# A change to a kernel

A Trainium2 kernel in raw Bass. Each change is traced through the code before it is run; then its result is given, and at the end why.

## The inputs

From the reference program:

~~~python
D_MODEL = 1024
BATCH = 1
SEQ = 256
DEPTH = 2
N_MIXERS = 2
N_SB_LAYERS = (DEPTH + 1) // 2
N_MLA_LAYERS = DEPTH // 2
Q_BLOCK = 128
EPS = 1e-6
SB_HEADS = 16
SB_HEAD_DIM = D_MODEL // SB_HEADS
MLA_HEADS = 16
MLA_Q_LORA = 256
MLA_KV_LORA = 128
MLA_NOPE_DIM = 64
MLA_ROPE_DIM = 32
MLA_V_DIM = 64
ROPE_THETA = 10000.0
D_FF = 2816
FFN_RESIDUAL_WEIGHT = 0.5
N_NORMS_PER_LAYER = 6
N_A_LAYERS = DEPTH // 2
N_B_LAYERS = DEPTH - N_A_LAYERS
M_HEADS = 4
M_DV = D_MODEL // M_HEADS
M_DK = M_DV // 2
M_CHUNK = 64
GATE_CAP = 15.0
M_QK_W = M_HEADS * M_DK
M_V_W = M_HEADS * M_DV
M_IN_COLS = 2 * M_QK_W + 2 * M_V_W + 2 * M_HEADS
M_SPLITS = [M_QK_W, 2 * M_QK_W, 2 * M_QK_W + M_V_W, 2 * M_QK_W + 2 * M_V_W, 2 * M_QK_W + 2 * M_V_W + M_HEADS]
A_HEAD_DIM = 64
A_Q_HEADS = D_MODEL // A_HEAD_DIM
A_KV_HEADS = 4
A_GROUP = A_Q_HEADS // A_KV_HEADS
WINDOW = 128
ROPE_DIM = A_HEAD_DIM // 4
ROPE_THETA_2 = 500000.0
D_FF_2 = 4 * D_MODEL
PLE_DIM = 256
LN_EPS = 1e-5
def setup_inputs(seed=0):
    out = dict(first_inputs(seed))
    for name, value in second_inputs(seed + 1).items():
        if name != "x":
            out[name + "_2"] = value
    return out
def setup_inputs(seed=0):
    import zlib
    import numpy as np
    out = dict(_drawn_inputs(seed))
    spreads = {}
    factors = {'a_b_igate_2': 64.0,
     'a_head_norm_g_2': 36.907,
     'kv_b_2': 8.0,
     'b_b_q_2': 50.167,
     'b_sinks_2': 8.0,
     'b_b_o_2': 4.262,
     'ple_b_gate_2': 8.0}
    for name, (base, spread) in spreads.items():
        noise = np.random.default_rng([zlib.crc32(name.encode()), seed]).standard_normal(out[name].shape)
        drawn = base * np.exp(spread * noise) if base else spread * noise
        out[name] = __import__('jax').numpy.asarray(drawn.astype(out[name].dtype))
    for name, factor in factors.items():
        out[name] = (out[name] * factor).astype(out[name].dtype)
    return out
~~~

## The kernel

This version passes the check below. Parts that the changes do not touch are left out, as marked.

~~~python
from contextlib import ExitStack
import numpy as np
import concourse.bass as bass
from concourse import mybir
F32 = mybir.dt.float32
F32R = mybir.dt.float32r
I32 = mybir.dt.int32
ALU = mybir.AluOpType
ACT = mybir.ActivationFunctionType
AX = mybir.AxisListType
P = 128
S = 256
T = S // P
D = 1024
KD = D // P
BANK = 512
RAW = 2
RING = 4
UNIT = 2048
GW = 256
FF = 2816
FG = FF // GW
FF2 = 4096
MG = FF2 // GW
EPS = 1e-6
LN_EPS = 1e-5
HEADS = 16
# ... lines 28 to 30 left out
NG = 12 * KD + 3
# ... lines 32 to 61 left out
def build(nc, a, out):
    ctx = ExitStack()
    with ctx:
# ... lines 65 to 70 left out
        xT = sb("turned_halves", [P, 2, KD, S], F32R)
        xTh, xTl = xT[:, 0], xT[:, 1]
# ... lines 73 to 107 left out
        acc = ctx.enter_context(nc.psum_tensor("acc", [P, T, D], F32))
# ... lines 109 to 135 left out
        mix_high = sem("mixed_turned_high")
        mix_kept = sem("mixed_turned_kept")
        turned = sem("turned")
        turned_high = sem("turned_high_ready")
        turned_kept = sem("turned_kept")
# ... lines 141 to 167 left out
        def col_units(w):
            return w.rearrange("(k p) (g n) -> g p k n", p=P, n=GW)
# ... lines 170 to 205 left out
        def ring(tensor, u):
            if tensor is raw:
# ... lines 208 to 236 left out
        def column_half(c):
            return slice(c * BANK, (c + 1) * BANK)
# ... lines 239 to 304 left out
        def sb_out(j, r=slice(0, S)):
            if j < 6:
                return hTh[:, j // 2, j % 2, r], hTl[:, j // 2, j % 2, r]
            return xTh[:, j, r], xTl[:, j, r]
        def sb_rows(n):
            return wk[:, n, :] if n < 2 else acc[:, n % 2, BANK:D]
        def rope(E, order, rows, sin, cos, n, at, tiles=range(T)):
# ... lines 312 to 317 left out
            for t in tiles:
                c = cos[:, t, :].unsqueeze(1).broadcast_to([P, heads, n])
                s_ = sin[:, t, :].unsqueeze(1).broadcast_to([P, heads, n])
                for dst, src, by in ((0, x1, c), (1, x2, s_), (2, x2, c), (3, x1, s_)):
                    last = E.tensor_tensor(prods[dst][:, t], src[:, t], by, ALU.mult)
                    if not (t == tiles[-1] and dst == 3):
                        order.count(last)
            order.link(last)
            for t in tiles:
                last = E.tensor_tensor(x1[:, t], prods[0][:, t], prods[1][:, t], ALU.subtract)
                order.count(last)
                last = E.tensor_tensor(x2[:, t], prods[2][:, t], prods[3][:, t], ALU.add)
# ... lines 330 to 338 left out
        def _(sp):
            def load(u, src, k, n):
                if u == 0:
                    return
                if raw_before[u] is not None:
# ... lines 344 to 349 left out
            def ffn(U, l, f):
                w_in, w_out = ffn_in[l][f], ffn_out[l][f]
                for r in range(FG):
                    gate, up, down = ffn_units(U, r)
                    load(gate, w_in[r], 8, GW)
                    load(up, w_in[FG + r], 8, GW)
# ... lines 356 to 358 left out
            def mlp(U, l):
                for r in range(MG):
                    load(mlp_up_unit(U, r), mlp_up[l][r], 8, GW)
# ... lines 362 to 365 left out
            def quarters(U, w, col=0, halves=2):
                w = quarter_units(w[:, col:col + halves * BANK])
# ... lines 368 to 375 left out
            def columns(U, w, col, n):
                w = col_units(w[:, col:col + n * GW])
                for j in range(n):
                    load(U + j, w[j], 8, GW)
# ... lines 380 to 384 left out
            for s, (name, U, n) in enumerate(plan):
                if name == "ffn":
                    ffn(U, n // 2, n % 2)
                if name == "sb":
# ... lines 389 to 391 left out
                    for j in range(4):
                        load(U + 4 + 2 * j, qk[j], 8, GW)
                        load(U + 5 + 2 * j, qk[4 + j], 8, GW)
# ... lines 395 to 434 left out
        def _(pool):
# ... lines 436 to 452 left out
            for col, theta, width in ((0, 10000.0, ROPE), (16, 500000.0, ROPE2)):
                for j, f in enumerate(inverse_frequencies(theta, width)):
                    ins = nc.gpsimd.memset(inv_freq[:, col + j:col + j + 1], float(f))
# ... lines 456 to 506 left out
                        else:
                            pool.wait_ge(x_ready, T * (s + 1))
                    v = VECTORS[n][0]
                    pool.dma_start(vec[:, n % 3, 0:v.shape[0]], v.partition_broadcast(P)).then_inc(vec_loaded[n % 3], 16)
                    sent[0] += 1
            order = Chain(pool, pool_order)
            sent, used = [0], 0
            for s, (name, U, n) in enumerate(plan):
                vectors(used + 3)
                if name == "mla":
                    mla_stage()
                if name == "mlstm":
                    mlstm_stage(s, used)
                if name == "swa":
                    swa_stage()
                    vectors(used + 5)
                used += VECTORS_USED[name]
        @block.tensor
        def _(pe):
            def wait_unit(u):
                pe.wait_ge(unit_ready, u + 1)
            def product(dst, left, right, first, last):
                (lh, ll), (rh, rl) = left, right
                nc.tensor.matmul(dst, lh, rh, start=first, stop=False)
                nc.tensor.matmul(dst, lh, rl, start=False, stop=False)
                return nc.tensor.matmul(dst, ll, rh, start=False, stop=last)
            fresh, mix_fresh = [None] * T, [None]
            def turn_half(name, c):
                for t in range(T):
                    pe.wait_ge(mixed, MIXED_AT[name] + T * c + t + 1)
                    for k in range(4 * c, 4 * c + 4):
                        at = (k % 2) * S + t * P
                        mm = nc.tensor.transpose(mix_bank(name, k // 2)[:, at:at + P], xn[:, t, k * P:(k + 1) * P],
                                                 ident[:, :])
                        if t == T - 1 and k % 2:
                            mm.then_inc(mix_turned, 1)
            def turn(m, src, ready, t, scaled=False, first_half=None):
                if first_half is None:
                    pe.wait_ge(*ready(t))
                else:
                    pe.wait_ge(x_half, first_half + t + 1)
                for k in range(KD):
                    if first_half is not None and k == KD // 2:
                        pe.wait_ge(*ready(t))
                    dst = wk[:, k // 2, t * S + (k % 2) * P:t * S + (k % 2 + 1) * P]
                    rows = (xn if scaled and t else src)[:, t, k * P:(k + 1) * P]
                    if scaled and t == 0:
                        mm = nc.tensor.matmul(dst, rows, scales[:, :], start=True, stop=True)
                    else:
                        mm = nc.tensor.transpose(dst, rows, ident[:, :])
# ... lines 557 to 569 stand in the diff
                for k in range(KD):
                    mm = product(wk[:, bank, h * S:(h + 1) * S], (wh[:, k, c], wl[:, k, c]),
                                 (xTh[:, k, :], xTl[:, k, :]), k == 0, k == KD - 1)
                return mm
            def group_up(u, bank):
                wait_unit(u)
                half_up(u, 0, bank)
                half_up(u, 1, bank).then_inc(unit_done, 1)
            def joined_half(u, h, bank):
                wh, wl = slot(whi, u, 8), slot(wlo, u, 8)
                c = slice(h * P, (h + 1) * P)
                both = wk[:, bank + h, :]
                for k in range(KD):
                    nc.tensor.matmul(both.rearrange("p (c s) -> p c s", c=2), wh[:, k, c], xT[:, :, k, :], start=k == 0, stop=False,
                                     skip_group_check=True)
                for k in range(KD):
                    mm = nc.tensor.matmul(both[:, 0:S], wl[:, k, c], xTh[:, k, :], start=False, stop=k == KD - 1,
                                          skip_group_check=True)
                return mm
            def group_joined(u, bank):
                wait_unit(u)
                joined_half(u, 0, bank)
# ... lines 592 to 604 stand in the diff
                    if t:
                        turn_second()
                    for j in range(2):
                        if t == 0:
                            if u + j:
                                wait_unit(u + j)
                            else:
                                pe.wait_ge(first_low, 1)
                        mm = part(j, t)
                        if t:
                            mm.then_inc(unit_done, 1)
            def turn_hidden(dst, rows):
                for k in range(2):
                    for t in range(T):
                        mm = nc.tensor.transpose(dst[:, k * S + t * P:k * S + (t + 1) * P], rows(k, t), ident[:, :])
                mm.then_inc(hidden_turned, 1)
            def down_tile(u, b, t, first, last):
                wh, wl = slot(whi, u, 2), slot(wlo, u, 2)
                r = slice(t * P, (t + 1) * P)
                for k, c in ((0, 0), (1, 0), (0, 1), (1, 1)) if last else ((0, 0), (0, 1), (1, 0), (1, 1)):
                    n = slice(c * BANK, (c + 1) * BANK)
                    mm = product(acc[:, t, n], (hTh[:, b, k, r], hTl[:, b, k, r]),
                                 (wh[:, k, n], wl[:, k, n]), first and k == 0, last and k == 1)
                    if last and (k, c) == (1, 0):
                        mm.then_inc(half_result, 1)
                return mm
            def group_down(u, b, first):
                wait_unit(u)
                for t in range(T):
                    mm = down_tile(u, b, t, first, False)
                mm.then_inc(unit_done, 1)
            def last_down(u, hidden, buffers, r, between):
                for t in range(T):
                    for j in range(2):
                        if t == 0:
                            pe.wait_ge(hidden_ready, hidden + j)
                            wait_unit(u + j)
                        mm = down_tile(u + j, (r + j) % buffers, t, False, j == 1)
                        if t == T - 1:
                            mm.then_inc(unit_done, 1)
                            if j == 0:
                                between()
                    if t == 0:
# ... lines 648 to 658 stand in the diff
                    u = U + 2 * c
                    if c == 0 and turn_second is not None:
                        open_rows(u, lambda j, t: row_tile(u + j, dst(t, 0), 4 * j, t, n), turn_second)
                    elif last and c == halves - 1:
                        for t in range(T):
                            for h in range(2):
                                if t == 0:
                                    wait_unit(u + h)
                                mm = row_tile(u + h, dst(t, c), 4 * h, t, n)
                                if t == T - 1:
                                    mm.then_inc(unit_done, 1)
                            if t == 0:
                                mm.then_inc(result, 1)
                    else:
                        for h in range(2):
                            wait_unit(u + h)
                            for t in range(T):
                                mm = row_tile(u + h, dst(t, c), 4 * h, t, n)
                            mm.then_inc(unit_done, 1)
            def out_product(U, name, o):
                mix_fresh[0] = o
                for c in range(2):
                    wait_unit(U + c)
                    if name == "mlstm" and c:
                        pe.wait_ge(ml["den_read"], 2)
                    for t in range(T):
                        mm = row_tile(U + c, acc[:, t, c * BANK:(c + 1) * BANK], 0, t, BANK)
                        if t == T - 1:
                            mm.then_inc(unit_done, 1)
                        if (c, t) == ((1, 0) if name == "mlstm" else (0, 1)):
                            turn_half(name, 1)
                for t in range(T):
                    for c in range(2):
                        if t == 0:
                            wait_unit(U + 2 + c)
                        mm = row_tile(U + 2 + c, acc[:, t, c * BANK:(c + 1) * BANK], 4, t, BANK)
                        if t == T - 1:
                            mm.then_inc(unit_done, 1)
                        elif c == 0:
                            mm.then_inc(half_result, 1)
                    if t == 0:
                        mm.then_inc(result, 1)
            def ffn(U, H, turn_second, between):
                def down(r):
                    pe.wait_ge(hidden_ready, H + r + 1)
                    group_down(ffn_units(U, r + 1)[2], r % 2, r == 0)
                open_rows(U, lambda j, t: group_rows(U + j, t, j * GW), turn_second)
                group_joined(U + 2, 0)
                pe.wait_ge(hidden_made, H + 1)
                turn_hidden(turned_hidden(1, 0), lambda k, t: hid[:, 0, t * GW + k * P:t * GW + (k + 1) * P])
# ... lines 709 to 721 left out
            def mlp(U, H, turn_second, n):
                open_rows(U, lambda j, t: group_rows(U + j, t, j * GW), turn_second)
# ... lines 724 to 726 left out
                for r in range(2):
                    turn_hidden(turned_hidden(2, r), lambda k, t: hid[:, t, r * GW + k * P:r * GW + (k + 1) * P])
# ... lines 729 to 748 left out
            def sb_stage(U, turn_second):
                row_product(U, lambda t, c: acc[:, t, c * BANK:(c + 1) * BANK], turn_second=turn_second)
                def group(n, half):
# ... lines 752 to 755 left out
                    wh, wl = slot(whi, U + 4 + n, 8), slot(wlo, U + 4 + n, 8)
                    c = slice(half * P, (half + 1) * P)
                    for k in range(KD):
                        mm = product(sb_rows(n)[:, half * S:(half + 1) * S], (wh[:, k, c], wl[:, k, c]),
                                     (xTh[:, k, :], xTl[:, k, :]), k == 0, k == KD - 1)
                    if half:
                        mm.then_inc(unit_done, 1)
                def out_tile(u, c, k0, t):
                    wait_unit(u)
                    wh, wl = slot(whi, u, 4), slot(wlo, u, 4)
                    for k in range(4):
                        mm = product(acc[:, t, c * BANK:(c + 1) * BANK], sb_out(k0 + k, slice(t * P, (t + 1) * P)),
                                     (wh[:, k, :], wl[:, k, :]), k0 + k == 0, k0 + k == KD - 1)
# ... lines 769 to 784 left out
                def tails(h):
                    pe.wait_ge(sbs["softplus_ready"], h + 1)
                    z = wk[:, h % 4, :]
                    for half in (sb_high, sb_low):
# ... lines 789 to 791 left out
                        mm = nc.tensor.matmul(z[:, 0:QB], sb_masks[:, 0, :], sp, start=False, stop=half is sb_low,
# ... lines 793 to 845 left out
            def attention(name, sm, scores, between, turn_late=None):
# ... lines 847 to 860 left out
                def values(h):
# ... lines 862 to 868 left out
                    c = slice(n * HD, (n + 1) * HD)
# ... lines 870 to 894 left out
            def mla_stage(U, turn_second):
# ... lines 896 to 910 left out
                def q_tile(u, t, dsts):
                    wait_unit(u)
                    wh, wl = slot(whi, u, 2), slot(wlo, u, 2)
                    r = slice(t * P, (t + 1) * P)
                    for k in range(2):
                        for c, dst in enumerate(dsts):
                            n = slice(c * BANK, (c + 1) * BANK)
                            mm = product(dst, (xTh[:, k, r], xTl[:, k, r]), (wh[:, k, n], wl[:, k, n]), k == 0, k == 1)
# ... lines 919 to 945 left out
                wh, wl = whi[:, u % RING, :], wlo[:, u % RING, :]
                for j in range(PAIRS):
                    f = 2 + j
                    fill_free(mla_s, f)
                    for e in range(2):
                        c = slice((2 * j + e) * P, (2 * j + e + 1) * P)
                        mm = product(wk[:, (f + 2) % 4, e * S:(e + 1) * S], (wh[:, c], wl[:, c]), (xTh[:, 2, :], xTl[:, 2, :]), True, True)
                    mm.then_inc(mla_s["fill_ready"], 1)
                pe.wait_ge(mla_s["rows_kept_v"], 2)
                def v_tile(t):
                    wh, wl = slot(whi, u, HEADS), slot(wlo, u, HEADS)
                    r = slice(t * P, (t + 1) * P)
                    for c in range(2):
                        h = slice(8 * c, 8 * c + 8)
                        mm = product(acc[:, t, c * BANK:(c + 1) * BANK], (xTh[:, 2, r], xTl[:, 2, r]),
                                     (wh[:, h, NOPE:P], wl[:, h, NOPE:P]), True, True)
# ... lines 962 to 987 left out
            def mlstm_stage(U, turn_second, o):
# ... lines 989 to 991 left out
                wh, wl = slot(whi, u, 8), slot(wlo, u, 8)
                for k in range(KD):
                    mm = product(wk[0:8, 0, 0:S], (wh[:, k, 0:8], wl[:, k, 0:8]), (xTh[:, k, :], xTl[:, k, :]), k == 0, k == KD - 1)
# ... lines 995 to 1023 left out
                def outputs(h):
                    pe.wait_ge(ml["weights_ready"], h + 1)
                    w = ml_scores[:, h, :]
                    for rhs, dst in ((lambda t: ml_v[:, t, h * M_DV:(h + 1) * M_DV], lambda t: ml_out(h, t)),
                                     (lambda t: neg_ones[:, 0:1], lambda t: ml_den(h // 2)[:, h % 2, t:t + 1])):
                        nc.tensor.matmul(dst(0), w[:, 0:P], rhs(0), start=True, stop=True)
                        nc.tensor.matmul(dst(1), w[:, P:S], rhs(0), start=True, stop=False)
                        mm = nc.tensor.matmul(dst(1), w[:, S:QB], rhs(1), start=False, stop=True)
# ... lines 1032 to 1098 left out
            def ple_stage(U, n, turn_second):
# ... lines 1100 to 1102 left out
                wh, wl = slot(whi, u, 2), slot(wlo, u, 2)
                for t in range(T):
                    r = slice(t * P, (t + 1) * P)
                    if t:
                        pe.wait_ge(ple_s["biased"], T * n + 1)
                    for c in range(2):
                        for k in range(2):
                            q = slice(c * BANK, (c + 1) * BANK)
                            dst = acc[:, 0, q] if t else wk[:, c, :]
                            mm = product(dst, (hTh[:, 1, k, r], hTl[:, 1, k, r]),
                                         (wh[:, k, q], wl[:, k, q]), k == 0, k == 1)
# ... lines 1114 to 1122 left out
            for s, (name, U, n) in enumerate(plan):
                scaled = name in ("ffn", "sb", "mla")
                def turn_rows(t, m=m, s=s, rows=rows, scaled=scaled):
                    turn(m, x, lambda t: (scales_ready, T * rows + t + 1) if scaled else (x_ready, T * s - 1 + t), t, scaled,
                         None if scaled or STAGES[s - 1] == "ple" else X_HALF_AT[s])
# ... lines 1128 to 1139 left out
                m, rows = m + 1, rows + scaled
# ... lines 1141 to 1160 left out
        def _(act):
# ... lines 1162 to 1188 left out
                halves[0] += 1
                act.wait_ge(squared, sums[0])
                act.wait_ge(half_sum, halves[0])
                A(stat[:, at + 2:at + 3], stat[:, at:at + 1], ACT.Sqrt, scale=scale / D,
                  bias=stat[:, 40 + at:41 + at]).then_inc(std_ready, 1)
            def keep_turned(m, gain, t, pairs=range(KD // 2)):
                r = slice(t * P, (t + 1) * P)
                for b in pairs:
                    act.wait_ge(turned, KD * m + 4 * t + b + 1)
                    if gain is None:
                        A(xTh[:, 2 * b:2 * b + 2, r], wk[:, b, t * S:(t + 1) * S].rearrange("p (k s) -> p k s", k=2),
                          ACT.Copy).then_inc(turned_high, 1)
                    else:
                        for k in (2 * b, 2 * b + 1):
                            ins = A(xTh[:, k, r], wk[:, b, t * S + (k % 2) * P:t * S + (k % 2 + 1) * P], ACT.Copy,
                                    scale=gain[:, k:k + 1])
                        ins.then_inc(turned_high, 1)
            def keep_mixed(name, o, pairs):
                for b in pairs:
                    act.wait_ge(mix_turned, KD // 2 * o + b + 1)
                    A(xTh[:, 2 * b:2 * b + 2, :].rearrange("p k s -> p (k s)"), mix_bank(name, b),
                      ACT.Copy).then_inc(mix_high, 1)
            def enter_first(m, gain):
                act.wait_ge(x_loaded[0], 16)
                root_mean_square(x[:, 0, :], 0, 4)
                act.wait_ge(first_landed, 16)
                A(slot(whi, 0, 8)[:, 0:4, :], slot(raw, 0, 8)[:, 0:4, :], ACT.Copy).then_inc(first_high, 1)
                act.wait_ge(gains_kept, 1)
                keep_turned(m, gain, 0, range(2))
                act.wait_ge(landed[0], 16)
                A(slot(whi, 0, 8)[:, 4:8, :], slot(raw, 0, 8)[:, 4:8, :], ACT.Copy).then_inc(high_ready, 1)
                next_unit[0] = 1
                keep_turned(m, gain, 0, range(2, KD // 2))
                split_to(2)
                act.wait_ge(x_loaded[1], 16)
                root_mean_square(x[:, 1, :], 1, 5)
                keep_turned(m, gain, 1)
                split_to(3)
            def leave_rms(s, half, U, m, gain, scaled):
                act.preload_act_table_set("sqrt_and_others")
                def result_square(t):
                    square_halves(t, acc[:, t, :], (half_done(s, U, t), whole_done(s, U, t)), t, 4.0 if half else 1.0)
                def row_square(t):
                    square_halves(t, x[:, t, :], ((x_half, X_HALF_AT[s] + t + 1), (x_ready, T * s - 1 + t)), 4 + t, 1.0)
                result_square(0)
                if scaled:
                    row_square(0)
                else:
                    keep_turned(m, gain, 0)
# ... lines 1238 to 1246 stand in the diff
                for t in range(T):
                    act.wait_ge(var_ready, T * norms + t + 1)
                    A(stat[:, 2 + t:3 + t], stat[:, 11 + 2 * t:12 + 2 * t], ACT.Sqrt,
                      bias=eps[:, 2:3]).then_inc(dev_ready, 1)
                    if t == 0:
                        keep_turned(m, None, 0)
                        split_to(U + 3)
                keep_turned(m, None, 1)
            def leave_ple(n, U, m):
                act.preload_act_table_set("sigmoid_and_others")
                for t in range(T):
                    act.wait_ge(ple_s["biased"], T * n + t + 1)
                    A(xn[:, t, :], xn[:, t, :], ACT.Sigmoid).then_inc(ple_s["gate"], 1)
                    if t == 0:
                        split_to(U + 2)
                if U < TOTAL:
                    keep_turned(m, None, 0)
                    split_to(U + 3)
                    keep_turned(m, None, 1)
            def hidden_step(h, back, bank, source, buffer, func, unit, splits, sums):
                act.wait_ge(unit_done, unit + 1)
                if sums:
                    split(splits[0])
                if h - back + 1 > 0:
                    act.wait_ge(hidden_ready, h - back + 1)
                if sums:
                    act.wait_ge(summed, sums)
                    A(hid[:, buffer, :], source, func).then_inc(act_ready, 1)
                else:
                    A(hid[:, buffer, :], wk[:, bank, :], func).then_inc(act_ready, 1)
                    split(splits[0])
                if len(splits) == 3:
                    split(splits[1])
                act.wait_ge(hidden_made, h + 1)
                A(hTh[:, buffer].rearrange("p k s -> p (k s)"), hid[:, buffer, :], ACT.Copy).then_inc(hidden_high, 1)
                split(splits[-1])
            def open_hidden(U, H, F, func, r):
                split(U + 3)
                act.wait_ge(unit_done, U + 2)
                if H:
                    act.wait_ge(hidden_ready, H)
                if r == 1:
                    A(hid[:, 0, :].rearrange("p (t n) -> p t n", t=T), acc[:, :, 0:GW], func).then_inc(act_ready, 1)
                else:
                    for t in range(T):
                        A(hid[:, t, :], acc[:, t, 0:BANK], func).then_inc(act_ready, 1)
                if r == 1:
                    split(U + 4)
                for j in range(r):
# ... lines 1296 to 1319 left out
            def sb_stage(U):
# ... lines 1321 to 1329 left out
                def weights(h):
                    act.wait_ge(sbs["logits_ready"], h + 1)
                    if h >= 4:
                        act.wait_ge(sbs["out_ready"], h - 3)
                    A(sb_a[:, h % 4, :], wk[:, h % 4, 0:QB], ACT.Exp).then_inc(sbs["weights_ready"], 1)
# ... lines 1335 to 1338 left out
                for p in range(PAIRS + 3):
# ... lines 1340 to 1342 left out
                    if 1 <= p <= PAIRS:
                        weights(2 * p - 2)
                        weights(2 * p - 1)
# ... lines 1346 to 1357 left out
            def keep_fills(sm, fills, first, dst, width, shift=0):
                for f in fills:
                    if f % 2 == 0:
                        act.wait_ge(sm["fill_ready"], f - first + 1)
                        j = f - fills[0]
                        A(dst[0:width, 2 * j:2 * j + 2, :], wk[0:width, (f + shift) % 4, :].rearrange(
                            "p (e s) -> p e s", e=2), ACT.Copy).then_inc(sm["fill_a"], 1)
            def attention(name, o, sm, sink):
# ... lines 1366 to 1371 left out
                for h in range(HEADS):
                    act.wait_ge(sm["max_ready"], h + 1)
                    for t, c in ((0, slice(0, P)), (1, slice(P, QB))):
# ... lines 1375 to 1384 left out
                    if sink and h in (8, HEADS - 1):
                        c = slice(0, HEADS) if h == 8 else slice(HEADS, 2 * HEADS)
# ... lines 1387 to 1389 left out
            def mla_stage(U, o):
# ... lines 1391 to 1399 left out
                def keep_cq(t):
                    act.wait_ge(mla_s["cq_turned"], t + 1)
                    for k in range(2):
                        ins = A(xTh[:, k, t * P:(t + 1) * P], wk[:, 0, k * S + t * P:k * S + (t + 1) * P], ACT.Copy,
                                scale=gain_cols[:, 96 + k:97 + k])
                    ins.then_inc(mla_s["cq_high"], 1)
                def keep_ckv(t):
                    act.wait_ge(mla_s["ckv_turned"], t + 1)
                    r = slice(t * P, (t + 1) * P)
                    A(xTh[:, 2, r], wk[:, 1, r], ACT.Copy, scale=gain_cols[:, 98:99]).then_inc(mla_s["ckv_high"], 1)
# ... lines 1410 to 1468 left out
            act.dma_start(gain_rows[0:12 * KD, :], g.rearrange("l n (k p) -> (l n k) p", p=P)).then_inc(gains_loaded, 16)
            act.dma_start(gain_rows[12 * KD:12 * KD + 2, :],
                          a["mla_q_norm"].rearrange("l (k p) -> (l k) p", p=P)).then_inc(gains_loaded, 16)
            act.dma_start(gain_rows[12 * KD + 2:NG, :], a["mla_kv_norm"]).then_inc(gains_loaded, 16)
# ... lines 1473 to 1475 left out
            for s, (name, U, n) in enumerate(plan + [(None, TOTAL, 0)]):
                scaled = name in ("ffn", "sb", "mla")
                gain = None
                if scaled:
                    col = {"ffn": (6 * (n // 2) + 4 * (n % 2)), "sb": 2, "mla": 8}[name] * KD
                    gain = gain_cols[:, col:col + KD]
                if before is None:
                    enter_first(m, gain)
                if before in ("ffn", "sb", "mla"):
# ... lines 1485 to 1487 left out
                    leave_rms(s, before == "ffn", U, m, gain, scaled)
# ... lines 1489 to 1511 left out
                if name in ("mla", "mlstm", "swa"):
                    keep_mixed(name, outs, range(2, KD // 2))
# ... lines 1514 to 1516 left out
        def _(dve):
# ... lines 1518 to 1527 left out
            def keep_turned(m, gain, t, pairs=range(KD // 2)):
                r = slice(t * P, (t + 1) * P)
                for b in pairs:
                    dve.wait_ge(turned_high, KD * m + 4 * t + b + 1)
                    if gain is None:
                        V.tensor_tensor(xTl[:, 2 * b:2 * b + 2, r], wk[:, b, t * S:(t + 1) * S].rearrange("p (k s) -> p k s", k=2),
                                        xTh[:, 2 * b:2 * b + 2, r].bitcast(F32), ALU.subtract).then_inc(turned_kept, 1)
                    else:
                        for k in (2 * b, 2 * b + 1):
                            ins = V.scalar_tensor_tensor(xTl[:, k, r], wk[:, b, t * S + (k % 2) * P:t * S + (k % 2 + 1) * P],
                                                         gain[:, k:k + 1], xTh[:, k, r].bitcast(F32),
                                                         ALU.mult, ALU.subtract)
                        ins.then_inc(turned_kept, 1)
            def keep_mixed(name, o, pairs):
                for b in pairs:
                    dve.wait_ge(mix_high, KD // 2 * o + b + 1)
                    V.tensor_tensor(xTl[:, 2 * b:2 * b + 2, :].rearrange("p k s -> p (k s)"), mix_bank(name, b),
                                    xTh[:, 2 * b:2 * b + 2, :].rearrange("p k s -> p (k s)").bitcast(F32),
                                    ALU.subtract).then_inc(mix_kept, 1)
# ... lines 1547 to 1564 left out
            def enter_first(m, gain):
                def first_half(c, after, done):
                    k = slice(4 * c, 4 * c + 4)
                    dve.wait_ge(after, 1)
                    V.tensor_tensor(slot(wlo, 0, 8)[:, k, :], slot(raw, 0, 8)[:, k, :], slot(whi, 0, 8)[:, k, :].bitcast(F32),
                                    ALU.subtract).then_inc(done, 1)
                dve.wait_ge(ident_ready, 1)
                scale_rows(0)
                gains()
                first_half(0, first_high, first_low)
                dve.wait_ge(gains_kept, 1)
                keep_turned(m, gain, 0, range(2))
                positions()
                first_half(1, high_ready, unit_ready)
                next_unit[0] = 1
                keep_turned(m, gain, 0, range(2, KD // 2))
                split_to(2)
                scale_rows(1)
                keep_turned(m, gain, 1)
                positions_turned()
                split_to(3)
            def mean_first(at, scale):
                means[0] += 1
                dve.wait_ge(half_squared, means[0])
                V.tensor_scalar(stat[:, 40 + at:41 + at], stat[:, 34 + at:35 + at], scale / D, scale * EPS,
                                ALU.mult, ALU.add).then_inc(half_sum, 1)
            def leave_rms(s, U, nv, m, gain, scaled, ahead):
                dve.wait_ge(vec_loaded[nv % 3], 16 * (nv // 3 + 1))
                def weighted(t):
                    for c, done in enumerate((half_done, whole_done)):
                        n = column_half(c)
                        dve.wait_ge(*done(s, U, t))
                        if c == 0:
                            mean_first(t, 4.0 if STAGES[s - 1] == "ffn" else 1.0)
                        else:
                            dve.wait_ge(squared, stds[0] + 1)
                        chain.count(V.tensor_tensor(xn[:, t, n], acc[:, t, n], vec[:, nv % 3, n], ALU.mult))
                def add(t):
                    for c, ready in enumerate((x_half, x_ready)):
                        n = column_half(c)
                        V.scalar_tensor_tensor(x[:, t, n], xn[:, t, n], stat[:, 8 + t:9 + t], x[:, t, n],
                                               ALU.mult, ALU.add).then_inc(ready, 1)
                    if scaled:
                        mean_first(4 + t, 1.0)
                def inverse(t):
                    wait_std()
                    chain.link(V.reciprocal(stat[:, 8 + t:9 + t], stat[:, 2 + t:3 + t]))
                weighted(0)
                inverse(0)
                add(0)
                if scaled:
                    scale_rows(0)
                else:
                    keep_turned(m, gain, 0)
# ... lines 1619 to 1627 stand in the diff
            def add_halves(dst, bank):
                return V.tensor_reduce(dst.rearrange("p (h s) -> p h s", h=2), joined(bank), AX.X, ALU.add)
            def keep_hidden(h, buffer, z):
                dve.wait_ge(act_ready, h + 1)
                V.tensor_tensor(hid[:, buffer, :], hid[:, buffer, :], z, ALU.mult).then_inc(hidden_made, 1)
            def low_hidden(h, buffer):
                dve.wait_ge(hidden_high, h + 1)
                V.tensor_tensor(hTl[:, buffer].rearrange("p k s -> p (k s)"), hid[:, buffer, :],
                                hTh[:, buffer].rearrange("p k s -> p (k s)").bitcast(F32),
                                ALU.subtract).then_inc(hidden_ready, 1)
            def open_hidden(U, H, r):
                split(U + 3)
                dve.wait_ge(unit_done, U + 2)
                if r == 1:
                    dve.wait_ge(act_ready, H + 1)
                    e = hid[:, 0, :].rearrange("p (t n) -> p t n", t=T)
                    V.tensor_tensor(e, e, acc[:, :, GW:2 * GW], ALU.mult).then_inc(hidden_made, 1)
                else:
                    for t in range(T):
                        dve.wait_ge(act_ready, H + t + 1)
                        V.tensor_tensor(hid[:, t, :], hid[:, t, :], acc[:, t, 0:BANK], ALU.mult).then_inc(hidden_made, 1)
                if r == 1:
                    split(U + 4)
                for j in range(r):
                    dve.wait_ge(hidden_high, H + j + 1)
                    V.tensor_tensor(hTl[:, j].rearrange("p k s -> p (k s)"), turned_hidden(r, j),
                                    hTh[:, j].rearrange("p k s -> p (k s)").bitcast(F32),
                                    ALU.subtract).then_inc(hidden_ready, 1)
                if r == 2:
                    split(U + 4)
                split(U + 5)
            def ffn(U, H):
                open_hidden(U, H, 1)
                for r in range(1, FG):
                    gate, up, _ = ffn_units(U, r)
                    dve.wait_ge(unit_done, gate + 1)
                    add_halves(hid[:, r % 2, :], 0).then_inc(summed, 1)
                    split(gate + 4)
                    dve.wait_ge(unit_done, up + 1)
                    if r < FG - 1:
                        chain.link(add_halves(whole, 2))
                        keep_hidden(H + r, r % 2, whole)
                        split(gate + 5)
                        low_hidden(H + r, r % 2)
                        split(gate + 6)
                    else:
                        keep_hidden(H + r, r % 2, wk[:, 2, :])
                        low_hidden(H + r, r % 2)
                        split(gate + 5)
# ... lines 1677 to 1748 left out
            def keep_fills(sm, fills, first, dst, width, shift=0):
                for f in fills:
                    if f % 2:
                        dve.wait_ge(sm["fill_ready"], f - first + 1)
                        j = f - fills[0]
                        V.tensor_copy(dst[0:width, 2 * j:2 * j + 2, :], wk[0:width, (f + shift) % 4, :].rearrange(
                            "p (e s) -> p e s", e=2)).then_inc(sm["fill_v"], 1)
            def attention(name, o, U, sm, scale, bias, sink, after_two):
# ... lines 1757 to 1779 left out
                def sink_terms(c):
                    n = slice(HEADS * c, HEADS * c + HEADS)
# ... lines 1782 to 1786 left out
                def outputs(c):
                    dve.wait_ge(sm["out_ready"], 8 * c + 8)
                    n = slice(HEADS * c, HEADS * c + HEADS)
# ... lines 1790 to 1818 left out
            def mla_stage(U, outs):
# ... lines 1820 to 1833 left out
                def lows_cq(t):
                    r = slice(t * P, (t + 1) * P)
                    dve.wait_ge(mla_s["cq_high"], t + 1)
                    for k in range(2):
                        V.scalar_tensor_tensor(xTl[:, k, r], wk[:, 0, k * S + t * P:k * S + (t + 1) * P],
                                               gain_cols[:, 96 + k:97 + k], xTh[:, k, r].bitcast(F32),
                                               ALU.mult, ALU.subtract).then_inc(mla_s["cq_kept"], 1)
                def lows_ckv(t):
                    r = slice(t * P, (t + 1) * P)
                    dve.wait_ge(mla_s["ckv_high"], t + 1)
                    V.scalar_tensor_tensor(xTl[:, 2, r], wk[:, 1, r], gain_cols[:, 98:99], xTh[:, 2, r].bitcast(F32),
                                           ALU.mult, ALU.subtract).then_inc(mla_s["ckv_kept"], 1)
                    V.tensor_copy(mla_kT[NOPE:MLA_W, 0, r], wk[NOPE:MLA_W, 1, S + t * P:S + (t + 1) * P]).then_inc(mla_s["ckv_kept"], 1)
                def first_q_low(c):
                    n = slice(c * UNIT // 2, (c + 1) * UNIT // 2)
# ... lines 1849 to 1882 left out
            def mlstm_stage(U, outs):
# ... lines 1884 to 1916 left out
                def keep_v(c):
                    dve.wait_ge(unit_done, U + 11 + 2 * c)
                    n = slice(c * BANK, (c + 1) * BANK)
# ... lines 1920 to 1922 left out
                def normalize(p):
# ... lines 1924 to 1939 left out
                    for j in js:
                        h, t = j // T, j % T
                        c = slice(h * M_DV, (h + 1) * M_DV)
# ... lines 1943 to 1945 left out
                    n = slice(4 * p, 4 * p + 4)
                    chain.link(V.reciprocal(ml_rs[:, n], ml_half[:, n]))
                    chain.link(V.tensor_tensor(ml_scale[:, n], ml_rs[:, n], ml_inv[:, n], ALU.mult))
                    for t in range(T):
                        for h in (2 * p, 2 * p + 1):
                            c, j = slice(h * M_DV, (h + 1) * M_DV), T * h + t
# ... lines 1952 to 1973 left out
            def swa_stage(U, outs, nv):
# ... lines 1975 to 1983 left out
                def keep_rows(c):
                    dve.wait_ge(unit_done, U + 4 + 2 * c)
                    n = slice(c * BANK, (c + 1) * BANK)
# ... lines 1987 to 2004 left out
            def leave_norm(s, U, norms, nv, bias, m):
                for n in (nv, nv + 1):
                    dve.wait_ge(vec_loaded[n % 3], 16 * (n // 3 + 1))
                def add(t, c):
                    dve.wait_ge(*(half_done, whole_done)[c](s, U, t))
                    n = column_half(c)
                    return V.scalar_tensor_tensor(x[:, t, n], x[:, t, n], ALPHA if bias is None else 1.0, acc[:, t, n],
# ... lines 2012 to 2033 left out
                keep_turned(m, None, 0)
# ... lines 2035 to 2040 left out
                keep_turned(m, None, 1)
# ... lines 2042 to 2046 left out
            def leave_ple(s, U, n, nv, m):
# ... lines 2048 to 2068 left out
                if U == TOTAL:
                    dve.wait_ge(ple_s["gate"], T * n + 2)
                    for c, done in enumerate((half_ready, x_ready)):
                        q = slice(c * BANK, (c + 1) * BANK)
# ... lines 2073 to 2080 left out
                if U < TOTAL:
                    keep_turned(m, None, 0)
# ... lines 2083 to 2085 left out
                if U < TOTAL:
                    keep_turned(m, None, 1)
# ... lines 2088 to 2094 left out
            def angles():
                dve.wait_ge(gains_kept, 2)
                dve.wait_ge(freq_ready, 24)
                for col, t, f, n in ((0, 0, 0, 16), (16, 1, 0, 16), (32, 2, 16, 8), (40, 3, 16, 8)):
                    chain.link(V.tensor_scalar(angle[:, col:col + n], inv_freq[:, f:f + n], pos[:, t:t + 1], None, ALU.mult))
# ... lines 2100 to 2113 left out
            for s, (name, U, n) in enumerate(plan + [(None, TOTAL, 0)]):
                scaled = name in ("ffn", "sb", "mla")
                gain = None
                if scaled:
                    col = {"ffn": (6 * (n // 2) + 4 * (n % 2)), "sb": 2, "mla": 8}[name] * KD
                    gain = gain_cols[:, col:col + KD]
                if before is None:
                    enter_first(m, gain)
                if before in ("ffn", "sb", "mla"):
                    leave_rms(s, U, nv, m, gain, scaled, 2 if name == "mla" else 3)
# ... lines 2124 to 2147 left out
                if name in ("mla", "mlstm", "swa"):
                    keep_mixed(name, outs, range(2, KD // 2))
# ... lines 2150 to 2166 left out
~~~

## The check

Each version is built for the chip and then run in the instruction-level simulator with its race detector on. The run must end, and the outputs must be finite and agree with the reference within bounds. A version can fail by a data race, a semaphore race, a deadlock, NaN or inf, wrong values, a read of memory that it has not written, or a refusal by the build. The simulator fills memory that was never written with NaN and refuses most reads of bytes that still belong to an earlier tile.

## Change 1, to the kernel above

~~~diff
--- before.py
+++ after.py
@@ -557,13 +557,24 @@
                     if k % 2:
                         mm.then_inc(turned, 1)
                 fresh[t] = m
-            def wait_turned(k, t):
-                if fresh[t] is not None and k % 2 == 0:
-                    pe.wait_ge(turned_kept, KD * fresh[t] + 4 * t + k // 2 + 1)
-                if mix_fresh[0] is not None and k % 2 == 0:
-                    pe.wait_ge(mix_kept, KD // 2 * mix_fresh[0] + k // 2 + 1)
-                if k >= KD - 2:
+            def wait_turned(b, t, of_rows):
+                if fresh[t] is not None:
+                    pe.wait_ge(of_rows, KD * fresh[t] + 4 * t + b + 1)
+                if mix_fresh[0] is not None:
+                    pe.wait_ge(mix_kept, KD // 2 * mix_fresh[0] + b + 1)
+            def pair_rows(dst, b, t, weights, k0):
+                r = slice(t * P, (t + 1) * P)
+                wait_turned(b, t, turned_high)
+                for k in (2 * b, 2 * b + 1):
+                    wh, wl = weights(k - k0)
+                    nc.tensor.matmul(dst, xTh[:, k, r], wh, start=k == 0, stop=False)
+                    nc.tensor.matmul(dst, xTh[:, k, r], wl, start=False, stop=False)
+                wait_turned(b, t, turned_kept)
+                for k in (2 * b, 2 * b + 1):
+                    mm = nc.tensor.matmul(dst, xTl[:, k, r], weights(k - k0)[0], start=False, stop=k == KD - 1)
+                if b == KD // 2 - 1:
                     fresh[t] = mix_fresh[0] = None
+                return mm
             def half_up(u, h, bank):
                 wh, wl = slot(whi, u, 8), slot(wlo, u, 8)
                 c = slice(h * P, (h + 1) * P)
@@ -592,13 +603,10 @@
                 joined_half(u, 1, bank).then_inc(unit_done, 1)
             def group_rows(u, t, col):
                 wh, wl = slot(whi, u, 8), slot(wlo, u, 8)
-                r = slice(t * P, (t + 1) * P)
-                for k in range(KD):
-                    if u == 0 and t == 0 and k == 4:
+                for b in range(KD // 2):
+                    if u == 0 and t == 0 and b == 2:
                         wait_unit(0)
-                    wait_turned(k, t)
-                    mm = product(acc[:, t, col:col + GW], (xTh[:, k, r], xTl[:, k, r]),
-                                 (wh[:, k, :], wl[:, k, :]), k == 0, k == KD - 1)
+                    mm = pair_rows(acc[:, t, col:col + GW], b, t, lambda k: (wh[:, k, :], wl[:, k, :]), 0)
                 return mm
             def open_rows(u, part, turn_second):
                 for t in range(T):
@@ -648,11 +656,8 @@
                         mm.then_inc(result, 1)
             def row_tile(u, dst, k0, t, n):
                 wh, wl = slot(whi, u, 4), slot(wlo, u, 4)
-                r = slice(t * P, (t + 1) * P)
-                for k in range(4):
-                    wait_turned(k0 + k, t)
-                    mm = product(dst, (xTh[:, k0 + k, r], xTl[:, k0 + k, r]), (wh[:, k, 0:n], wl[:, k, 0:n]),
-                                 k0 + k == 0, k0 + k == KD - 1)
+                for b in (k0 // 2, k0 // 2 + 1):
+                    mm = pair_rows(dst, b, t, lambda k: (wh[:, k, 0:n], wl[:, k, 0:n]), k0)
                 return mm
             def row_product(U, dst, halves=2, n=BANK, last=False, turn_second=None):
                 for c in range(halves):
@@ -1238,9 +1243,8 @@
                 result_square(1)
                 if scaled:
                     keep_turned(m, gain, 0)
+                    row_square(1)
                 split_to(U + 3)
-                if scaled:
-                    row_square(1)
                 keep_turned(m, gain, 1)
             def leave_norm(norms, U, m):
                 act.preload_act_table_set("sqrt_and_others")
@@ -1619,9 +1623,10 @@
                 weighted(1)
                 inverse(1)
                 if scaled:
-                    keep_turned(m, gain, 0)
+                    keep_turned(m, gain, 0, range(2))
                 add(1)
                 if scaled:
+                    keep_turned(m, gain, 0, range(2, KD // 2))
                     scale_rows(1)
                 keep_turned(m, gain, 1)
                 split_to(U + ahead)
~~~

### Trace

1. Hunks in diff order.
 - `wait_turned(b, t, of_rows)`: waits per pair b on a chosen semaphore. New `pair_rows` issues high products behind `turned_high` and low products behind `turned_kept`.
 - `group_rows`: four pairs into `acc[:, t, col:col+GW]`, with `wait_unit(0)` at b == 2.
 - `row_tile`: pairs k0//2 and k0//2+1 into `dst`.
 - ACT `leave_rms`: `row_square(1)` moves ahead of `split_to(U + 3)`.
 - DVE `leave_rms`: pairs 2 and 3 of `keep_turned(m, gain, 0, ...)` move behind `add(1)`.

2. Arithmetic. `product` gave xTh·wh, xTh·wl and xTl·wh for each k. `pair_rows` gives the same three terms for k = 2b and 2b+1. `start=k == 0` holds only for k=0's first matmul, and `stop` only for k=7's low matmul. For k0=4 the pairs are 2 and 3, and `weights(k - k0)` indexes 0..3. For k0=0, pairs 0 and 1 index 0..3. The lambda is called at once, so late binding does no harm. In `group_rows`, j=0 finishes its group at k=7 before j=1's start clears bits in that bank. Values are preserved.

3. Do the high reads have a writer behind them? ACT `keep_turned` increments `turned_high` once per pair, on its last instruction. Counts for stage m are 8m+1..8m+4 at t=0 and 8m+5..8m+8 at t=1, matching `KD * fresh[t] + 4 * t + b + 1`. Only ACT increments it, and ACT is strict FIFO. Low reads wait for the same number on `turned_kept`. Both waits come before `fresh[t]` is cleared at b=3, so j=1 may skip them.

4. Mixed path. Both calls wait `mix_kept` at 4o+b+1, which covers high and low for both t. `out_product` runs pairs 0 and 1 for t=0,1, and pairs 2 and 3 at t=0 under waits. It then clears `mix_fresh`. t=1 is covered, since each `keep_mixed` pair spans all S columns.

5. First stage. `first_low` covers k 0..3 of unit 0, used by pairs 0 and 1; pairs 2 and 3 come after `wait_unit(0)`. ACT waits `gains_kept` before its first `turned_high`, so DVE's gain work is still ahead of the early matmuls. DVE reaches `first_half(1, high_ready, unit_ready)` after pairs 0 and 1, whose transposes PE has already issued. No cycle appears.

6. DVE reorder: can `add(1)` block? Its `mean_first(5, 1.0)` waits `half_squared` from ACT's `row_square(1)`. ACT gets there after all four pairs of `keep_turned(m, gain, 0)`, which wait only on `turned`. PE's first turn issues all eight k after `scales_ready`, which `scale_rows(0)` has given. ACT does not wait for DVE's pairs 2 and 3. The order of squares is result 0, row 0, result 1, row 1, the same as the order of `mean_first` calls. PE waits pair 2's `turned_kept`, which DVE gives after `add(1)`. This closes without a cycle.

7. ACT `split_to` now follows `row_square(1)`. Its unit is not among the opening two, which must be ready before turn(1) in the old order too. `row_square(1)` needs only x halves and `half_sum`, both from DVE's `add(1)`. No cycle.

8. PSUM sharing in `wk`. turn(1) writes the t=1 columns of banks DVE reads for t=0. PE passes `turned_kept` 8m+4 inside the t=0 part before `turn_second()`, so those reads are over. At t=1 the same wait precedes `group_joined`.

9. The first wait before writing `acc[:, 0]` used to be on DVE (`turned_kept`) and is now on ACT. Which DVE reads of acc lost their order? After `leave_rms`, DVE's reads of acc[:,0] precede `scales_ready` or `x_ready` for t=0, and PE waits for that inside turn(0). Even with `first_half`, PE waits the full x_ready at k=4 before any row product. acc[:,1] is likewise behind turn(1). `leave_norm` reads `acc[:, t, n]` of its own t while producing x. These close.

10. PLE breaks the rule that t owns acc[:,t]. `dst = acc[:, 0, q] if t else wk[:, c, :]` puts row tile 1's projection in acc[:,0]. DVE can combine it only after the second gate; the printed final branch has `dve.wait_ge(ple_s["gate"], T * n + 2)`. For a following stage, turn(0) waits x_ready of t=0 alone, because `first_half` is None after "ple". ACT increments gate 2, then runs `keep_turned(m, None, 0)` and gives `turned_high`. PE may then start writing acc[:,0].

11. Is anything left to hold PE until DVE has read acc[:,0]? ACT's path proves only `biased` 2 and gate 2, which are what allow that read to begin. The old `turned_kept` wait put everything DVE issued before `keep_turned(m, None, 0)` ahead of the write. The new one does not. One pair copy on ACT covers 256 columns, while the DVE read covers 1024, so overlap is realistic. The Trainium skill's PSUM page says two engines on one bank and quadrant collide, reads against matmul writes included, with no arbitration.

12. Limits of step 11. The non-final body of DVE `leave_ple` is left out, and so are the destinations of the stage after PLE. If x_ready(0) followed the acc[:,0] read, the order would stand. A 512-column opening t=0 product cannot sit in `wk`, since turn(1) writes the t=1 columns of all four banks there, so acc is its likely home. Omitted callers of `wait_turned` are not visible either.

13. Weighing. Arithmetic, counts, the ACT/DVE reorder and wk sharing all close. The exposed place is PE's early write to acc[:,0] after PLE, whose former cover was DVE's program order through `turned_kept`. The printed lines show that cover gone and no replacement. The forecast is an unordered PSUM access there, with moderate confidence because of the omitted lines.

Verdict before the run: it fails with a data race (chance of passing: 42 in 100).

### Result

The version passed the check. It also gave the right result on a Trainium2 chip.

## Why change 1 passed

A near version failed with a data race:

~~~text
PsumBankConflict: PSUM bank conflict (core 0): PE WRITE(acc) and the earlier DVE READ(acc) both use PSUM bank 0, partitions 0-31, and nothing orders them: the earlier instruction is DVE instruction #609 and engine PE is only synchronized with DVE instructions through #608.
Prior Instruction I-13549 : DVE TensorTensor wait:S[mixed_turned_high]>=1 out=[dt.float32r@turned_halves_set+2048:[[4096, 128], [1, 512]]] in=[dt.float32@acc_set:[[2048, 128], [1, 512]], dt.float32@turned_halves_set:[[4096, 128], [1, 512]]] op=AluOpType.subtract  update:S[mixed_turned_kept]++1
[cut]
~~~

From that version to this one:

~~~diff
--- before.py
+++ after.py
@@ -558,17 +558,17 @@
                         mm.then_inc(turned, 1)
                 fresh[t] = m
-            def wait_turned(b, t, of_rows, of_mix):
+            def wait_turned(b, t, of_rows):
                 if fresh[t] is not None:
                     pe.wait_ge(of_rows, KD * fresh[t] + 4 * t + b + 1)
                 if mix_fresh[0] is not None:
-                    pe.wait_ge(of_mix, KD // 2 * mix_fresh[0] + b + 1)
+                    pe.wait_ge(mix_kept, KD // 2 * mix_fresh[0] + b + 1)
             def pair_rows(dst, b, t, weights, k0):
                 r = slice(t * P, (t + 1) * P)
-                wait_turned(b, t, turned_high, mix_high)
+                wait_turned(b, t, turned_high)
                 for k in (2 * b, 2 * b + 1):
                     wh, wl = weights(k - k0)
                     nc.tensor.matmul(dst, xTh[:, k, r], wh, start=k == 0, stop=False)
                     nc.tensor.matmul(dst, xTh[:, k, r], wl, start=False, stop=False)
-                wait_turned(b, t, turned_kept, mix_kept)
+                wait_turned(b, t, turned_kept)
                 for k in (2 * b, 2 * b + 1):
                     mm = nc.tensor.matmul(dst, xTl[:, k, r], weights(k - k0)[0], start=False, stop=k == KD - 1)
~~~

The easiest place to break is the mixed-output product. `keep_mixed` on DVE subtracts `xTh` from `mix_bank(name, b)` and increments `mix_kept`. `out_product` then writes `acc[:, t, c * BANK:(c + 1) * BANK]`, starting with bank 0.

The near version passed `mix_high` to the first wait of `pair_rows`. ACT gives that increment before DVE has read the bank. The message shows the DVE subtraction waiting `mixed_turned_high` >= 1, reading 512 columns at the start of `acc` and incrementing `mixed_turned_kept`. That is pair 0 with o = 0. PE is ordered only through #608 and the read is #609. The PE instruction is cut, so it is likely the first high matmul of `out_product`, at c = 0, t = 0.

In this version both calls of `wait_turned` execute `pe.wait_ge(mix_kept, KD // 2 * mix_fresh[0] + b + 1)`. The value is 1 for that pair, so the read has finished before the first write. Only the row path splits its wait into `turned_high` and `turned_kept`; its turned source is `wk`, while the printed row products write `acc`.

The deciding rule comes from the message and the PSUM page: a TensorE write and a VectorE access to one bank and quadrant must be ordered.

The trace in hindsight. Steps 10 and 11 led the forecast wrong. From `dst = acc[:, 0, q] if t else wk[:, c, :]` they inferred that DVE's read of that projection could still be open when PE writes `acc[:, 0]`. No printed line places that read after the `x_ready` that `turn` waits for. Step 12 admitted this, yet step 13 still forecast the race. The run found no race there.

Step 9 asked which DVE reads of `acc` had lost their order and omitted `keep_mixed`. Step 4 correctly found that both calls wait `mix_kept`, but used it only for the validity of `xTh` and `xTl`. `keep_mixed` also reads `mix_bank(name, b)`, and `mix_kept` is incremented by that reading instruction. The printed wait therefore also orders PE after the bank's last reader, which is why the mixed path could not be relaxed like the row path.

The remaining counts hold: four `turned_high` increments per tile, and `half_squared` served in the same order as the `mean_first` calls.

To carry over. When a TensorE wait is moved from the semaphore of a source's last reader to that of an earlier reader, check whether the matmul's destination shares a PSUM bank with that source. The old wait may be guarding the bank as well as the operand.
